# A change to a kernel

A Trainium2 kernel in raw Bass. Each change is traced through the code before it is run; then its result is given, and at the end why.

## The inputs

From the reference program:

~~~python
D_MODEL = 1024
BATCH = 1
SEQ = 512
DEPTH = 1
PLE_DIM = 256
D_FF = 2816
N_HEADS = 8
N_KV_HEADS = 2
HEAD_DIM = 64
HEADS_PER_GROUP = N_HEADS // N_KV_HEADS
NSA_WIDTH = N_HEADS * HEAD_DIM
KV_WIDTH = N_KV_HEADS * HEAD_DIM
S5_WIDTH = D_MODEL - NSA_WIDTH
S5_GROUP = 16
S5_GROUPS = S5_WIDTH // S5_GROUP
S5_STATE = 64
CMP_LEN = 32
CMP_STRIDE = 16
CMP_HIDDEN = 256
SEL_BLOCK = 64
SEL_TOPK = 16
WINDOW = 512
Q_BLOCK = 128
ROPE_THETA = 10000.0
RMS_EPS = 1e-6
NEG = -1e30
BIG = 1e9
IN_COLS = NSA_WIDTH + 6 * KV_WIDTH + 3 * N_HEADS + S5_WIDTH
DEPTH_2 = 2
D_RG = D_MODEL
RG_HEADS = 8
RG_HEAD_DIM = D_RG // RG_HEADS
D_ML = D_MODEL
ML_HEADS = 4
ML_HEAD_DIM = D_ML // ML_HEADS
D_MIX = D_RG + D_ML
D_IN = 2 * D_RG + 3 * D_ML
CONV_WIDTH = 4
RG_C = 8.0
ML_CHUNK = 128
EPS = 1e-6
_drawn_inputs = setup_inputs
def setup_inputs(seed=0):
    out = dict(first_inputs(seed))
    for name, value in second_inputs(seed + 1).items():
        if name != "x":
            out[name + "_2"] = value
    return out
def setup_inputs(seed=0):
    import zlib
    import numpy as np
    out = dict(_drawn_inputs(seed))
    spreads = {}
    factors = {'norm_ffn1': 2.755,
     'norm_mix': 3.773,
     'cmp_pe_k': 8.0,
     'cmp_pe_v': 3.057,
     's5_a_re': 64.0,
     's5_a_im': 2.874,
     's5_log_dt': 2.899,
     's5_b_re': 4.05,
     's5_b_im': 4.067,
     's5_c_re': 4.102,
     's5_c_im': 4.021,
     's5_b_glu': 8.0,
     'norm_ffn2': 3.112,
     'norm_ple': 6.803,
     'norm_g_2': 8.0,
     'rg_conv_b_2': 5.302,
     'rg_w_a_2': 2.871,
     'rg_b_a_2': 23.766,
     'rg_b_x_2': 8.0,
     'ml_conv_b_2': 8.0,
     'ml_w_if_2': 8.0,
     'ml_norm_g_2': 8.0,
     'final_g_2': 8.15}
    for name, (base, spread) in spreads.items():
        noise = np.random.default_rng([zlib.crc32(name.encode()), seed]).standard_normal(out[name].shape)
        drawn = base * np.exp(spread * noise) if base else spread * noise
        out[name] = jnp.asarray(drawn.astype(out[name].dtype))
    for name, factor in factors.items():
        out[name] = (out[name] * factor).astype(out[name].dtype)
    return out
~~~

## The kernel

This version passes the check below. Parts that the changes do not touch are left out, as marked.

~~~python
from contextlib import ExitStack
import numpy as np
import concourse.bass as bass
from concourse import mybir
ALU = mybir.AluOpType
ACT = mybir.ActivationFunctionType
F32 = mybir.dt.float32
F32R = mybir.dt.float32r
AXX = mybir.AxisListType.X
P = 128
T = 512
KD = 8
NEG = -1e30
EPS = 1e-6
VEC_COLS = [
    ("norm_ffn1", 8), ("norm_mix", 8), ("norm_ffn2", 8), ("norm_ple", 8), ("norm_final", 8),
    ("a_re", 16), ("a_im", 16), ("log_dt", 16), ("s5_d", 4), ("b_glu", 4), ("pe_k", 16), ("pe_v", 16),
# ... lines 18 to 26 left out
CONST_COLS = [("cos", T), ("sin", T), ("ident", P), ("ones", P), ("rot", P), ("causal", P),
              ("cneg", 128), ("c01", 128), ("sel_i", P), ("sel_f", P)]
# ... lines 29 to 31 left out
    CONST_AT[_name] = (_n, _w)
    _n += _w
NCONST = _n
def adas(half, i):
    if half == 0:
        return 2 if i >= 10 else 0
    return 0 if i > 10 else 3 if i < 8 else 2
def out2_order():
    return [(m, c) for c in range(2) for m in range(5)] + [(m, c) for m in range(5, 8) for c in range(2)]
def plan():
    out = []
    def ffn(z):
        for half in range(2):
            for mi in range(11):
                out.extend(("w13" + z, (half * 11 + mi) * 2 + x, 1024, True) for x in range(2))
# ... lines 47 to 54 stand in the diff
    out.extend(("w_pg", m, 1024, True) for m in range(8))
    for l in range(2):
        for part in (0, 2, 1):
            out.extend(("w_in2", 40 * l + 8 * part + m, 1024, True) for m in range(8))
        out.extend(("ml_wqk", 4 * l + c, 1024, False) for c in range(4))
        out.extend(("ml_wv", 2 * l + c, 1024, False) for c in range(2))
        out.extend(("ml_wvT", 2 * l + c, 1024, False) for c in range(2))
        out.extend(("w_in2", 40 * l + 8 * part + m, 1024, True) for part in (3, 4) for m in range(8))
        out.extend(("w_out2", 16 * l + 2 * m + c, 1024, True) for m, c in out2_order())
    return out
class Queue:
    def __init__(self, sem):
        self.sem, self.n, self.ops, self.seen = sem, 0, [], {}
    def wait(self, *tokens):
        for t in tokens:
            if t is None:
                continue
            if isinstance(t, list):
# ... lines 73 to 78 left out
    def __call__(self, fn, *tokens, sig=True):
        self.wait(*tokens)
        if sig:
# ... lines 82 to 87 left out
    def last(self):
        return (self.sem, self.n)
def program(nc, D, out):
    ctx = ExitStack()
    with ctx:
# ... lines 93 to 105 left out
        HNH, HNL = tiles_(sb("HNH", KD * T, F32R)), tiles_(sb("HNL", KD * T, F32R))
        HX = place("HX", at_hn, 2 * KD * T)
        TMPf = sb("TMP", 4 * T)
        TMP = tiles_(TMPf)
        SQf = sb("SQ", 2 * T)
        SQ = tiles_(SQf)
        ACC = sb("ACC", T)[:, :]
        RSf = sb("RS", 2 * T)
        RS, RR = RSf[:, 0:T], RSf[:, T:2 * T]
        CONST = sb("CONST", NCONST)
# ... lines 116 to 118 left out
        TOK = sb("TOK", 8)[:, :]
# ... lines 120 to 123 left out
        NSLOT, SLOT = 3, 1408
        RAW = sb("RAW", NSLOT * SLOT)
        NW = 3
        WHI, WLO = sb("WHI", NW * SLOT, F32R), sb("WLO", NW * SLOT, F32R)
# ... lines 128 to 130 left out
        PS = [ctx.enter_context(nc.psum_tensor(f"PS{b}", [P, T], F32)) for b in range(8)]
        def const(name):
            a, w = CONST_AT[name]
            return CONST[:, a:a + w]
        def vec(name, i=None, n=1):
            a, w = VEC_AT[name]
            return VEC[:, a:a + w] if i is None else VEC[:, a + i:a + i + n]
        COS, SIN, IDENT, ONES, ROT = (const(n) for n in ("cos", "sin", "ident", "ones", "rot"))
# ... lines 139 to 148 left out
        def fetch():
# ... lines 150 to 153 left out
            src = D[name] if i is None else D[name][i]
# ... lines 155 to 157 left out
            sp.ops.append(lambda e: e.dma_start(raw, src).then_inc(slot_sem[s], 16))
            tok = (slot_sem[s], 16 * (k // NSLOT + 1))
# ... lines 160 to 165 left out
            hi, lo = WHI[:, w * SLOT:w * SLOT + n], WLO[:, w * SLOT:w * SLOT + n]
            th = A(act, hi, raw, ACT.Copy, tok, w_free[w])
            tl = TT(dve, lo, raw, hi.bitcast(F32), ALU.subtract, th)
# ... lines 169 to 189 left out
        def chunk(name, i, shape):
            raw, s, tok = ask(name, i, False)
            return shaped(raw, shape), s, tok
# ... lines 193 to 195 left out
        def wchunk(name, i, k, m=P):
            hi, lo, w, th, tl = ask(name, i, True)
            return shaped(hi, (k, m)), shaped(lo, (k, m)), w, th, tl
        def wrelease(w, *tokens):
            w_free[w] = list(tokens)
            ahead()
        own = [0]
        def load(dst, src, q=sp, *tokens):
            s = sem(f"s_ld{own[0]}")
            own[0] += 1
            q.wait(*tokens)
            q.ops.append(lambda e: e.dma_start(dst, src).then_inc(s, 16))
            return (s, 16)
        banks = [(b, []) for b in range(7)]
        STAT = PS[7]
        def take():
            b, tokens = banks.pop(0)
            pe.wait(*tokens)
            return b
        def give(b, *tokens):
            banks.append((b, list(tokens)))
        def mm(o, l, r, start=True, stop=True, *tokens, sig=False):
            return pe(lambda e: e.matmul(o, l, r, start=start, stop=stop, skip_group_check=True), *tokens, sig=sig)
        def tr(o, i, ident, *tokens, sig=False):
            return pe(lambda e: e.transpose(o, i, ident), *tokens, sig=sig)
# ... lines 221 to 226 left out
        def dense3(o, w, xh, xl, xt, off=0, n=None, start=True, stop=True):
            hi, lo, _, th, tl = w
# ... lines 229 to 235 left out
        def A(q, o, i, f, *tokens, **kw):
            return q(lambda e: e.activation(o, i, f, **kw), *tokens)
        def TT(q, o, a, b, op, *tokens):
            return q(lambda e: e.tensor_tensor(o, a, b, op), *tokens)
        def TS(q, o, a, s1, s2, op0, op1, *tokens):
            if op1 is None:
                return q(lambda e: e.tensor_scalar(o, a, s1, None, op0), *tokens)
            return q(lambda e: e.tensor_scalar(o, a, s1, s2, op0, op1), *tokens)
        def STT(o, a, s, b, op0, op1, *tokens):
            return dve(lambda e: e.scalar_tensor_tensor(out=o, in0=a, scalar=s, in1=b, op0=op0, op1=op1), *tokens)
        def RECIP(o, i, *tokens):
            return dve(lambda e: e.reciprocal(o, i), *tokens)
        def bc(ap, axis, shape):
            return ap.unsqueeze(axis).to_broadcast(shape)
        M_, A_, S_ = ALU.mult, ALU.add, ALU.subtract
        def everyone():
            return [pe.last, act.last, dve.last, pool.last]
        def ar(at, *shape):
            n = int(np.prod(shape))
            assert at + n <= NAR, (at, shape)
            v = AR[:, at:at + n]
            if len(shape) == 2:
                v = v.rearrange("p (a b) -> p a b", b=shape[1])
            if len(shape) == 3:
                v = v.rearrange("p (a b c) -> p a b c", b=shape[1], c=shape[2])
            return v
        t_vec = load(VEC[:, :], D["vecs"])
        t_xs = [load(H[:, 2 * c:2 * c + 2, :], D["xT"][:, 2 * c:2 * c + 2, :], act) for c in range(4)]
        t_const = load(CONST[:, :], D["consts"], act)
# ... lines 265 to 269 left out
        def square(k, acc, tok, scale=1.0):
# ... lines 271 to 285 left out
        def rstd_fast(dst, tokens_, n, ready, free, x=None):
# ... lines 287 to 294 left out
            d2 = RECIP(s2, s1, a)
            for j in range(4):
                t2 = mm(PS[b][:, P * j:P * j + P], TOK[:, 4 + j:5 + j].to_broadcast([P, P]), IDENT, True, True, d2, sig=j == 3)
# ... lines 298 to 339 left out
        tmp_free = [[], [], [], []]
        HIDHk, HIDLk = [HIDH[:, k, :] for k in range(11)], [HIDL[:, k, :] for k in range(11)]
        def ffn(w13, w2, xt, post, pre=None, side=lambda half, i: None):
            hid_free = pre
            for half in range(2):
                hidt = []
                for mi in range(11):
                    bs = []
# ... lines 348 to 379 left out
                hid_free = t
# ... lines 381 to 385 left out
        CpR, CpI = ar(6144, 16, 32), ar(6656, 16, 32)
# ... lines 387 to 393 left out
        def s5_params():
            dt, x, th, k, r, cs, sn, t1, t2, arr, aii, br, bi, den = (sm(i) for i in range(14))
# ... lines 396 to 450 left out
            while d < P:
                sh = [P, 16, d]
# ... lines 453 to 455 left out
                cw, sw = c1_.to_broadcast(sh), s1_.to_broadcast(sh)
                for o, (x1, x2), op in ((TC, (cw, sw), S_), (TSN, (sw, cw), A_)):
# ... lines 458 to 461 left out
                yield
            s5_ready.append(t)
        def softplus_neg(dst, x):
            y, z, z2, acc, t1 = (LA[:, 16 * i:16 * i + 16] for i in range(5))
            t = A(act, y, x, ACT.Abs, t_vec, dve.last)
            t = A(act, y, y, ACT.Exp, t, scale=-1.0)
            t = TS(dve, z, y, 2.0, None, A_, None, t)
            t = RECIP(z, z, t)
            t = TT(dve, z, z, y, M_, t)
            t = TT(dve, z2, z, z, M_, t)
            t = TS(dve, acc, z2, 1.0 / 19, 1.0 / 17, M_, A_, t)
            for n in (15, 13, 11, 9, 7, 5, 3, 1):
                t = TT(dve, acc, acc, z2, M_, t)
                t = TS(dve, acc, acc, 1.0 / n, None, A_, None, t)
            t = TT(dve, acc, acc, z, M_, t)
            t = TS(dve, t1, x, -1.0, 0.0, M_, ALU.max, t)
            return STT(dst, acc, 2.0, t1, M_, A_, t)
# ... lines 479 to 483 left out
        s5_ready = []
        params = s5_params()
        ca_ready = []
        def side(half, i):
            if half == 0 and i < 10:
                next(params, None)
                next(params, None)
            if (half, i) == (0, 9):
                ada_start(s5_ready)
                t = softplus_neg(CA, vec("rg_lam"))
                ca_ready.append(TS(dve, CA, CA, -8.0, None, M_, None, t))
            for _ in range(adas(half, i)):
                ada()
        xt_mix = [None] * KD
# ... lines 498 to 504 stand in the diff
        GT, GX = ar(18432, 4, 24), ar(18528, 4, 24)
        CM, CS = ar(18624, 32), ar(18656, 32)
        HIDc = ar(18688, 2, 64)
        KCC = ar(18816, 64)
        VC = ar(18880, 128)
        ST4 = ar(19008, 7, 4)
# ... lines 511 to 523 stand in the diff
                w = wchunk("w_inA", c, 8)
                b = take()
                t = dense3(PS[b][:, :], w, HNHk, HNLk, xt_mix)
                wrelease(w[2], t)
                yield b, t, need_rs()
        tiles = w_in_tiles()
        ut = []
        for m in range(4):
            b, t, r = next(tiles)
            a = TT(dve, U[:, m, :], PS[b][:, :], RS, M_, t, r, t_pre)
            give(b, a)
            ut.append(a)
        b = take()
        for j in range(4):
            t = tr(PS[b][:, P * j:P * j + P], RS[:, P * j:P * j + P], IDENT, r, t_const, sig=j == 3)
        t_rt = A(act, RT, PS[b][:, :].rearrange("p (j x) -> p j x", j=4)[:, :, 0], ACT.Copy, t, t_pre)
        give(b, t_rt)
        ot = [None] * 8
# ... lines 542 to 548 stand in the diff
            def tables(t16):
                return bc(TC[:, t16, :], 1, [P, 4, P]), bc(TSN[:, t16, :], 1, [P, 4, P])
            def drive(b, j):
                t16 = 2 * b + j
                y4, rows = t16 // 4, slice(32 * (t16 % 4), 32 * (t16 % 4) + 32)
                bR = take()
# ... lines 555 to 565 stand in the diff
                give(bR, d4)
                give(bI, d3)
                e1 = TT(pool, vr, vr, t1, A_, d1, d2)
                e2 = TT(pool, vi, vi, t2, S_, d3, d4)
                temp_free[k1], temp_free[k2] = [e1], [e2]
                return e1, e2
            def scan(b, c, vt, carry):
                cols = slice(P * c, P * c + P)
# ... lines 574 to 586 stand in the diff
                TT(dve, E2[:, 0, :], li_, se, M_)
                t = TT(dve, E2[:, 1, :], li_, ce, M_)
# ... lines 589 to 595 stand in the diff
                d1 = TT(pool, f4(t1), f4(vr), s4, M_, sc, temp_free[k1])
                d2 = TT(pool, f4(t2), f4(vi), s4, M_, temp_free[k2])
                d3 = TT(pool, f4(vr), f4(vr), c4, M_, d1)
                d4 = TT(pool, f4(vi), f4(vi), c4, M_, d2)
                def add():
                    e1 = TT(dve, vr, vr, t2, S_, d3)
                    e2 = TT(dve, vi, vi, t1, A_, d4)
                    temp_free[k1], temp_free[k2] = [e2], [e1]
                    return e1, e2
                return add
            def read(b, done):
                nonlocal bY
                y4 = b // 2
                if b % 2 == 0:
                    bY = take()
                for j in range(2):
# ... lines 612 to 643 stand in the diff
        s5g = s5()
        def s5_step(n=1):
            for _ in range(n):
                next(s5g, None)
# ... lines 648 to 787 stand in the diff
            K_ = KSL if kind == 1 else KW
            b = take()
            t = mm(PS[b][:, 0:nk], Q[r, i, P * qt:P * qt + P], K_[r, 0:nk], True, True,
                   kt["ksl"], kt["kw"], qt_[i], sig=True)
            u = unit[0] % 4
            unit[0] += 1
            st = ST4[:, u, :]
            d = TT(dve, PS[b][:, nk - P:nk], PS[b][:, nk - P:nk], const("causal"), A_, t)
            d = dve(lambda e: e.tensor_reduce(st[:, 0:1], PS[b][:, 0:nk], AXX, ALU.max, negate=True), d, p_free[u])
            a = A(act, PB[:, u, 0:nk], PS[b][:, 0:nk], ACT.Exp, d, p_free[u], bias=st[:, 0:1], accum_out=st[:, 1:2])
            give(b, a)
            def scale():
                d = RECIP(st[:, 2:3], st[:, 1:2], a)
                d = TT(dve, st[:, 3:4], st[:, 2:3], GT[:, qt, 8 * kind + 2 * i + hf:8 * kind + 2 * i + hf + 1], M_, d, gt)
                return TS(dve, PB[:, u, 0:nk], PB[:, u, 0:nk], st[:, 3:4], None, M_, None, d)
            return u, scale
        def flip(i, kind, qt, hf, u, tok):
            b = take()
# ... lines 806 to 853 stand in the diff
        sg = []
        for m in range(4):
            w, s, wt = chunk("w_glu", m, (4, P))
            b = take()
            t = dense(PS[b][:, :], [w[:, k, :] for k in range(4)], [U[:, k, :] for k in range(4)], wt, ot[4:8])
            release(s, t)
            a = A(act, TMP[:, m, :], PS[b][:, :], ACT.Sigmoid, t, tmp_free[m], bias=vec("b_glu", m))
            give(b, a)
            sg.append(a)
        for m in range(4):
            ot[4 + m] = TT(dve, U[:, m, :], U[:, m, :], TMP[:, m, :], M_, sg[m], t)
            tmp_free[m] = [ot[4 + m]]
        att_done = everyone()
        xt = [None] * KD
        post = next_norm("norm_ffn2", xt, lambda: att_done)
        rhs = [Q[:, i, :] for i in range(4)] + [U[:, i, :] for i in range(4)]
        for m in range(KD):
            w, s, wt = chunk("w_out", m, (8, P))
            b = take()
            t = dense(PS[b][:, :], [w[:, k, :] for k in range(8)], rhs, wt, ot)
# ... lines 874 to 878 left out
        WP = ar(0, 2, 1024)
        PT_ = ar(2048, 2, T)
        t_wp = load(AR[:, 0:2048], D["w_ple"], sp, att_done)
        t_p = load(PT_, D["pT"], sp)
        ffn("w13b", "w2b", xt, next_norm("norm_ple", xt_ple, lambda: x13[0]), pre=[t, att_done])
        ACC2 = ar(3072, T)
        for m in range(KD):
            b2 = take()
            t2 = dense(PS[b2][:, :], [WP[:, k, P * m:P * m + P] for k in range(2)], [PT_[:, k, :] for k in range(2)], t_wp, [t_p] * 2)
            w = wchunk("w_pg", m, 8)
            b = take()
            t = dense3(PS[b][:, :], w, HNHk, HNLk, xt_ple)
            wrelease(w[2], t)
            r = need_rs()
            q = m % 4
            d = TT(dve, TMP[:, q, :], PS[b][:, :], RS, M_, r, t, tmp_free[q])
# ... lines 895 to 910 left out
        t2 = colsum(ACC2, tb)
# ... lines 912 to 919 left out
        for l in range(2):
# ... lines 921 to 960 left out
            RX, IX, CX = Q2, K2, XC
# ... lines 962 to 968 left out
            pend = []
# ... lines 970 to 990 left out
            for m in range(8):
# ... lines 992 to 999 left out
                p1 = TT(pool, IX[:, hh, :], IX[:, hh, :], CX[:, hh, :], M_, itk[hh], ct[hh])
                q = hh % 4
                th = A(act, TMP[:, q, :], RX[:, hh, :], ACT.Tanh, rt[hh], t_ca, tmp_free[q], scale=ca)
                a = A(act, RX[:, hh, :], RX[:, hh, :], ACT.Exp, th, scale=ca)
                a2 = A(act, CX[:, hh, :], RX[:, hh, :], ACT.Square, a, p1, t_g)
# ... lines 1005 to 1008 left out
            for hh in range(8):
                d, p1, a = ax[hh]
                a2 = A(act, CX[:, hh, :], CX[:, hh, :], ACT.Sqrt, d, scale=-1.0)
# ... lines 1012 to 1031 left out
            for z, (dst, lst) in enumerate(((Q2, qtk), (K2, ktk))):
                for c in range(2):
                    w, s, wt = chunk("ml_wqk", 4 * l + 2 * z + c, (4, 256))
# ... lines 1035 to 1046 left out
            for c in range(2):
                w, s, wt = chunk("ml_wv", 2 * l + c, (4, 256))
# ... lines 1049 to 1059 left out
            for c in range(2):
                w, s, wt = chunk("ml_wvT", 2 * l + c, (4, 256))
# ... lines 1062 to 1182 left out
            RH = XR
# ... lines 1184 to 1187 left out
            for m in range(8):
# ... lines 1189 to 1200 left out
                d2 = STT(Q2[:, m, :], Q2[:, m, :], vec("ml_norm_g", 8 * l + m), RH[:, h, :], M_, M_, r)
                normed.append(TT(dve, Q2[:, m, :], Q2[:, m, :], K2[:, m, :], M_, d2, d))
            proj_done = t
            tmp_free = [[ts] for _ in range(4)]
            sq_free[:] = [ts, ts]
            for m in range(8):
                hi = A(act, HNH[:, m, :], Q2[:, m, :], ACT.Copy, normed[m], proj_done)
# ... lines 1208 to 1224 left out
        r1, _ = rstd_fast(RS, [ACC], 1024.0, [ta], None)
# ... lines 1226 to 1244 left out
def _tiles(w, mc):
    k, m = w.shape
    return np.ascontiguousarray(w.reshape(k // P, P, m // mc, mc).transpose(2, 1, 0, 3).reshape(m // mc, P, -1))
def _cols(v):
    return v.reshape(-1, P).T
def _consts():
# ... lines 1251 to 1256 left out
    c["sin"] = np.concatenate([-sin, sin, -sin, sin], 0)
# ... lines 1258 to 1262 left out
    tok = np.arange(4)[None, :, None] * P + i[:, None, None]
    end = np.arange(32)[None, None, :] * 16 + 31
    ok = (end <= tok) & (np.arange(32)[None, None, :] < 31)
    c["cneg"] = np.where(ok, 0.0, NEG).reshape(P, 128)
    c["c01"] = ok.astype(np.float32).reshape(P, 128)
    for z, n in enumerate(("sel_i", "sel_f")):
        s = np.zeros((P, P))
        for h in range(4):
            s[4 * z + h, 32 * h] = 1.0
        c[n] = s
    return np.ascontiguousarray(np.concatenate([c[n] for n, _ in CONST_COLS], 1).astype(np.float32))
def _layout(I):
    f = np.float32
    A = {}
    A["xT"] = np.ascontiguousarray(I["x"][0].T.reshape(8, P, T).transpose(1, 0, 2))
    A["pT"] = np.ascontiguousarray(I["p"][0, 0].T.reshape(2, P, T).transpose(1, 0, 2))
    for z, n in (("a", "ffn1"), ("b", "ffn2")):
        w1, w3 = (_tiles(I[f"{n}_w{k}"][0], P) for k in (1, 3))
        A["w13" + z] = np.ascontiguousarray(np.stack([w1, w3], 1).reshape(44, P, 1024))
        w2 = I[f"{n}_w2"][0]
        A["w2" + z] = np.concatenate([_tiles(w2[1408 * k:1408 * k + 1408], P) for k in range(2)], 0)
    perm = np.concatenate([h * 64 + np.arange(64) for i in range(4) for h in (i, 4 + i)])
# ... lines 1285 to 1294 stand in the diff
    for n in ("wk1", "wv1"):
        a = I["cmp_" + n][0]
        A[n] = np.concatenate([_tiles(a[512 * k:512 * k + 512], 256) for k in range(4)], 0)
    bc = np.zeros((P, 2048), f)
    for z, n in enumerate(("s5_b_re", "s5_b_im")):
        b = I[n][0]
        for g in range(32):
            y4, j, g2 = g // 8, (g % 8) // 2, g % 2
            bc[32 * j + 16 * g2:32 * j + 16 * g2 + 16, 512 * z + P * y4 + 64 * g2:512 * z + P * y4 + 64 * g2 + 64] = b[g].T
    for z, n in enumerate(("s5_c_re", "s5_c_im")):
        c = I[n][0]
        for g in range(32):
            t, g2 = g // 2, g % 2
            at = 1024 + 512 * z + 32 * t + 16 * g2
            bc[64 * g2:64 * g2 + 64, at:at + 16] = c[g].T
    A["s5_bc"] = bc
    A["w_glu"] = _tiles(I["s5_w_glu"][0], P)
    wo = I["w_out"][0]
    A["w_out"] = _tiles(np.concatenate([wo[:512][perm], wo[512:]], 0), P)
    A["w_pg"] = _tiles(I["w_ple_gate"][0], P)
    A["w_ple"] = _tiles(I["w_ple"][0], 1024)[0]
    A["c"] = np.ascontiguousarray(I["c_2"].reshape(1024))
    wa = np.concatenate([I["w_ada_2"][l].T.reshape(24, P, 1024) for l in range(2)], 0)
    A["w_ada"] = np.ascontiguousarray(wa)
    A["w_in2"] = np.concatenate([_tiles(I["w_in_2"][l], P) for l in range(2)], 0)
    A["rg_w"] = np.ascontiguousarray(np.stack([np.concatenate(
# ... lines 1321 to 1323 left out
    A["ml_wqk"] = np.ascontiguousarray(np.concatenate([heads4(I[n][l]) for l in range(2) for n in ("ml_w_q_2", "ml_w_k_2")]))
    A["ml_wv"] = np.ascontiguousarray(np.concatenate([heads4(I["ml_w_v_2"][l]) for l in range(2)]))
    A["ml_wvT"] = np.ascontiguousarray(np.concatenate([heads4(I["ml_w_v_2"][l].transpose(0, 2, 1)) for l in range(2)]))
    A["w_if"] = np.ascontiguousarray(np.stack([I["ml_w_if_2"][l].reshape(24, P, 8).transpose(1, 0, 2).reshape(P, 192) for l in range(2)]))
    A["w_out2"] = np.concatenate([_tiles(I["w_out_2"][l], P).reshape(8, P, 2, 1024).transpose(0, 2, 1, 3).reshape(16, P, 1024)
                                  for l in range(2)], 0)
    two = lambda a: np.concatenate([_cols(a[l]) for l in range(2)], 1)
    conv = lambda a: np.concatenate([_cols(a[l, i]) for l in range(2) for i in range(4)], 1)
# ... lines 1332 to 1346 left out
def kernel(**inputs):
    import concourse.bacc as bacc
    from concourse.bass_utils import run_bass_kernel_spmd
    I = {k: np.asarray(v) for k, v in inputs.items()}
    nc = bacc.Bacc("TRN2", target_bir_lowering=False, num_devices=1)
    arrays, D = {}, {}
    for name, a in _layout(I).items():
        arrays[f"in_{name}"] = a
        D[name] = nc.dram_tensor(f"in_{name}", a.shape, mybir.dt.from_np(a.dtype), kind="ExternalInput").ap()
# ... lines 1356 to 1360 left out
~~~

## The check

Each version is built for the chip and then run in the instruction-level simulator with its race detector on. The run must end, and the outputs must be finite and agree with the reference within bounds. A version can fail by a data race, a semaphore race, a deadlock, NaN or inf, wrong values, a read of memory that it has not written, or a refusal by the build. The simulator fills memory that was never written with NaN and refuses most reads of bytes that still belong to an earlier tile.

## Change 1, to the kernel above

~~~diff
--- before.py
+++ after.py
@@ -47,8 +47,9 @@
             out.extend(("w2" + z, half * 8 + m, 1408, True) for m in range(8))
     ffn("a")
     out.extend(("w_inA", c, 1024, True) for c in range(12))
-    out.extend((f"w_inV{z}", None, 1024 + 192 * z, True) for z in range(2))
-    out.extend((n, c, 1024, False) for n in ("wk1", "wv1") for c in range(4))
+    out.extend(("wk1", c, 1024, False) for c in range(4))
+    out.extend(("w_inV", z, 1120, True) for z in range(2))
+    out.extend(("wv1", c, 1024, False) for c in range(4))
     out.extend(("w_glu", m, 512, False) for m in range(4))
     out.extend(("w_out", m, 1024, False) for m in range(8))
     ffn("b")
@@ -498,7 +499,11 @@
         ffn("w13a", "w2a", xt, next_norm("norm_mix", xt_mix, lambda: x13[0]), side=side)
         t_s5, t_ca = s5_ready[0], ca_ready[0]
         t_pre = everyone()
-        V_ = [[ar(at_v, 2, T) for at_v in pair] for pair in ((9216, 10240), (11264, 12288), (5120, 19456))]
+        V_ = [[ar(at_v, 2, T) for at_v in pair] for pair in ((9216, 10240), (11264, 12288))]
+        XAp = ar(5120, 2, T)
+        XBp = ar(19456, 16, 2, 31)
+        CEf = ar(5120, 1024)
+        CE = CEf.rearrange("p (a b c) -> p a b c", b=8, c=32)
         Q = ar(13312, 4, T)
         KC, KSL, KW, VCT = (AR[:, 15360 + T * i:15360 + T * (i + 1)] for i in range(4))
         VT = ar(17408, 4, 256)
@@ -511,13 +516,9 @@
         E1, E2, E3 = ar(19040, 2, 2), ar(19048, 2, 2), ar(19056, 2, 2)
         RT = ar(19064, 4)
         WK2, WV2 = ar(19072, 2, 128), ar(19328, 2, 64)
-        PT = HX[:, 0:4096].rearrange("p (h k t) -> p h k t", h=2, k=4)
-        XBp = HX[:, 0:1984].rearrange("p (s i g c) -> p s i g c", s=2, i=16, g=2)
-        PB = HX[:, 4096:6144].rearrange("p (a t) -> p a t", t=T)
-        XAp = HX[:, 4096:5120].rearrange("p (g t) -> p g t", t=T)
-        CEf = HX[:, 6144:7168]
-        CE = CEf.rearrange("p (a b c) -> p a b c", b=8, c=32)
-        PTC = HX[:, 7168:8192].rearrange("p (a b) -> p a b", b=T)
+        PTb = [HX[:, 2048 * i:2048 * i + 2048].rearrange("p (k t) -> p k t", t=T) for i in range(3)] + [TMP]
+        PB = HX[:, 6144:8192].rearrange("p (a t) -> p a t", t=T)
+        PTC = [KC, VCT]
         t_wg = load(AR[:, 19072:19456], D["small_w"], act, t_pre)
         def w_in_tiles():
             for c in range(12):
@@ -542,7 +543,7 @@
         def s5():
             temps = [SQ[:, 0, :], SQ[:, 1, :], RR, ACC]
             temp_free = [[sq_free[0], sq_free[1], acc_free[0]] for _ in range(4)]
-            c_done = [None] * 3
+            c_done = [None] * 2
             bY = None
             def f4(x):
                 return x.rearrange("p (c t) -> p c t", t=P)
@@ -555,11 +556,11 @@
                 tR = mm(PS[bR][:, :], SBr[rows, y4, :], U[rows, y4, :], True, True, ut[y4], t_sb, sig=True)
                 bI = take()
                 tI = mm(PS[bI][:, :], SBi[rows, y4, :], U[rows, y4, :], True, True, sig=True)
-                vr, vi = V_[b % 3][0][:, j, :], V_[b % 3][1][:, j, :]
+                vr, vi = V_[b % 2][0][:, j, :], V_[b % 2][1][:, j, :]
                 c4, s4 = tables(t16)
                 k1, k2 = 2 * j, 2 * j + 1
                 t1, t2 = temps[k1], temps[k2]
-                d1 = TT(dve, f4(vr), f4(PS[bR][:, :]), c4, M_, tR, c_done[b % 3], t_s5, t_pre)
+                d1 = TT(dve, f4(vr), f4(PS[bR][:, :]), c4, M_, tR, c_done[b % 2], t_s5, t_pre)
                 d2 = TT(dve, f4(t1), f4(PS[bI][:, :]), s4, M_, tI, temp_free[k1])
                 d3 = TT(dve, f4(vi), f4(PS[bI][:, :]), c4, M_)
                 d4 = TT(dve, f4(t2), f4(PS[bR][:, :]), s4, M_, temp_free[k2])
@@ -574,13 +575,13 @@
                 for j in range(2):
                     rho = RHO[:, 2 * b + j:2 * b + j + 1].to_broadcast([P, P])
                     for z in range(2):
-                        v = V_[b % 3][z][:, j, cols]
+                        v = V_[b % 2][z][:, j, cols]
                         ini = 0.0 if c == 0 else E3[:, z, j:j + 1]
                         sc = dve(lambda e, v=v, rho=rho, ini=ini: e.tensor_tensor_scan(
                             out=v, data0=rho, data1=v, initial=ini, op0=M_, op1=A_), vt[j][z], carry)
                 if c == 3:
                     return sc, None
-                lr_, li_ = V_[b % 3][0][:, :, P * c + P - 1], V_[b % 3][1][:, :, P * c + P - 1]
+                lr_, li_ = V_[b % 2][0][:, :, P * c + P - 1], V_[b % 2][1][:, :, P * c + P - 1]
                 ce, se = TC[:, 2 * b:2 * b + 2, P - 1], TSN[:, 2 * b:2 * b + 2, P - 1]
                 TT(dve, E1[:, 0, :], lr_, ce, M_, sc)
                 TT(dve, E1[:, 1, :], lr_, se, M_)
@@ -589,7 +590,7 @@
                 TT(dve, E3[:, 0, :], E1[:, 0, :], E2[:, 0, :], S_, t)
                 return sc, TT(dve, E3[:, 1, :], E1[:, 1, :], E2[:, 1, :], A_)
             def back(b, j, sc):
-                vr, vi = V_[b % 3][0][:, j, :], V_[b % 3][1][:, j, :]
+                vr, vi = V_[b % 2][0][:, j, :], V_[b % 2][1][:, j, :]
                 c4, s4 = tables(2 * b + j)
                 k1, k2 = 2 * j, 2 * j + 1
                 t1, t2 = temps[k1], temps[k2]
@@ -612,32 +613,29 @@
                     t16 = 2 * b + j
                     r = 32 * (t16 % 4)
                     o = PS[bY][r:r + 32, :]
-                    mm(o, CpR[:, t16, :], V_[b % 3][0][:, j, :], True, False, done[j][0])
-                    tY = mm(o, CpI[:, t16, :], V_[b % 3][1][:, j, :], False, True, done[j][1], sig=True)
-                c_done[b % 3] = tY
+                    mm(o, CpR[:, t16, :], V_[b % 2][0][:, j, :], True, False, done[j][0])
+                    tY = mm(o, CpI[:, t16, :], V_[b % 2][1][:, j, :], False, True, done[j][1], sig=True)
+                c_done[b % 2] = tY
                 if b % 2:
                     ot[4 + y4] = STT(U[:, y4, :], U[:, y4, :], vec("s5_d", y4), PS[bY][:, :], M_, A_, tY)
                     give(bY, ot[4 + y4])
             vt, adds = {}, {}
             for b in range(-1, 9):
-                carry = None
-                for c in range(4) if 0 <= b < 8 else (2,):
-                    if c == 2:
-                        done = [add() for add in adds.pop(b - 1, ())]
-                        if done:
-                            yield
-                        if b + 1 < 8:
-                            vt[b + 1] = []
-                            for j in range(2):
-                                vt[b + 1].append(drive(b + 1, j))
-                                yield
-                        if done:
-                            read(b - 1, done)
-                            yield
-                    if 0 <= b < 8:
-                        sc, carry = scan(b, c, vt[b], carry)
+                carry = sc = None
+                for c in range(4 if 0 <= b < 8 else 0):
+                    sc, carry = scan(b, c, vt[b], carry)
+                    yield
+                if b >= 1:
+                    done = [add() for add in adds.pop(b - 1)]
+                    yield
+                    read(b - 1, done)
+                    yield
+                if b + 1 < 8:
+                    vt[b + 1] = []
+                    for j in range(2):
+                        vt[b + 1].append(drive(b + 1, j))
                         yield
-                if 0 <= b < 8:
+                if sc is not None:
                     adds[b] = [back(b, j, sc) for j in range(2)]
             sq_free[0] = temp_free[0] + temp_free[1]
             sq_free[1] = acc_free[0] = sq_free[0] + temp_free[2] + temp_free[3]
@@ -648,140 +646,160 @@
         def rope(b, t, dst, scale, q):
             a = STT(TMP[:, q, :], PS[b][:, :], scale, RS, M_, M_, t, r, tmp_free[q])
             give(b, a)
-            b2 = take()
-            t2 = mm(PS[b2][:, :], ROT, TMP[:, q, :], True, True, a, t_const, sig=True)
-            p1 = TT(pool, dst, TMP[:, q, :], COS, M_, a, t_pre)
-            d = TT(dve, TMP[:, q, :], PS[b2][:, :], SIN, M_, t2, p1)
-            give(b2, d)
-            d2 = TT(pool, dst, dst, TMP[:, q, :], A_, d)
-            tmp_free[q] = [d2]
-            return d2
-        s5_step(2)
-        qt_, kt = [], {}
-        names = [("q", 0), ("q", 1), ("q", 2), ("q", 3), ("kc", KC), ("ksl", KSL), ("kw", KW), ("vc", VCT)]
-        pend = None
-        for i, (nm, dst) in enumerate(names):
-            b, t, r = next(tiles)
-            if pend is not None:
-                pend()
-            s5_step(3)
-            if nm == "vc":
-                a = TT(dve, VCT, PS[b][:, :], RS, M_, t, r, t_pre)
-                give(b, a)
-                kt["vc"] = a
-                pend = None
-            elif nm == "q":
-                def pend(b=b, t=t, m=dst, i=i):
-                    qt_.append(rope(b, t, Q[:, m, :], 0.125, i % 4))
-            else:
-                def pend(b=b, t=t, d=dst, nm=nm, i=i):
-                    kt[nm] = rope(b, t, d, 1.0, i % 4)
-        vtt = [None] * 4
-        for z in range(2):
-            hi, lo, wi, th, tl = wchunk(f"w_inV{z}", None, 8, P + 24 * z)
-            for tt in range(4):
-                b = take()
-                o = PS[b][:, 0:P + 24 * z]
-                for k in range(8):
-                    xh, xl = HNH[:, k, P * tt:P * tt + P], HNL[:, k, P * tt:P * tt + P]
-                    mm(o, xh, hi[:, k, :], k == 0, False, th, xt_mix[k][0])
-                    mm(o, xh, lo[:, k, :], False, False, tl)
-                    t = mm(o, xl, hi[:, k, :], False, k == 7, xt_mix[k][1], sig=k == 7)
-                vtt[tt] = A(act, VT[:, tt, P * z:P * z + P], PS[b][:, 0:P], ACT.Copy, t, t_rt, t_pre, scale=RT[:, tt:tt + 1])
-                a2 = vtt[tt]
-                if z:
-                    a2 = A(act, GX[:, tt, :], PS[b][:, P:P + 24], ACT.Copy, t, scale=RT[:, tt:tt + 1])
-                give(b, a2)
-                s5_step(2)
-            wrelease(wi, t)
-        t_z = t
-        gt = A(act, GT, GX, ACT.Sigmoid, a2)
-        xa_free = None
-        hid_free = None
-        kc_t = vc_t = None
-        for z, (src, tok, pe_name, wname) in enumerate((("kc", kt["kc"], "pe_k", "wk1"), ("vc", kt["vc"], "pe_v", "wv1"))):
-            srct = KC if z == 0 else VCT
+            def rest():
+                b2 = take()
+                t2 = mm(PS[b2][:, :], ROT, TMP[:, q, :], True, True, a, t_const, sig=True)
+                p1 = TT(pool, dst, TMP[:, q, :], COS, M_, a, t_pre)
+                d = TT(dve, TMP[:, q, :], PS[b2][:, :], SIN, M_, t2, p1)
+                give(b2, d)
+                d2 = TT(pool, dst, dst, TMP[:, q, :], A_, d)
+                tmp_free[q] = [d2]
+                return d2
+            return rest
+        xa = [None]
+        xbt, xb_free, hidc_free, cmp_t = {}, [None], [None], {}
+        def pairs_of(z):
+            src, tok = (KC, kt["kc"]) if z == 0 else (VCT, kt["vc"])
             lt = []
             for g in range(2):
-                lt.append(load(XAp[0:64, g, :], srct[64 * g:64 * g + 64, :], act, tok, xa_free, t_z))
-                lt.append(load(XAp[64:128, g, 0:T - 1], srct[64 * g:64 * g + 64, 1:T], act))
+                lt.append(load(XAp[0:64, g, :], src[64 * g:64 * g + 64, :], act, tok, xa[0], t_pre))
+                lt.append(load(XAp[64:128, g, 0:T - 1], src[64 * g:64 * g + 64, 1:T], act))
+            return lt
+        def positions(z, lt):
             for g in range(2):
                 for a_ in range(2):
                     v = XAp[:, g, :].rearrange("p (c r two) -> p r c two", r=8, two=2)[:, :, a_:a_ + 31, 0]
-                    xa_free = TT(dve, XBp[:, z, 8 * a_:8 * a_ + 8, g, :], v,
-                                 bc(vec(pe_name, 8 * a_, 8), 2, [P, 8, 31]), A_, lt, t_z)
-            s5_step(2)
+                    xa[0] = TT(dve, XBp[:, 8 * a_:8 * a_ + 8, g, :], v,
+                               bc(vec(("pe_k", "pe_v")[z], 8 * a_, 8), 2, [P, 8, 31]), A_, lt, xb_free[0], t_pre)
+            xbt[z] = xa[0]
+        def compress(z):
             bs = [take(), take()]
             for c in range(4):
-                w, s, wt = chunk(wname, c, (4, 256))
+                w, s, wt = chunk(("wk1", "wv1")[z], c, (4, 256))
                 for mt in range(2):
                     for i in range(4):
                         ii = 4 * c + i
                         t = mm(PS[bs[mt]][:, 0:62], w[:, i, P * mt:P * mt + P],
-                               XBp[:, z, ii, :, :].rearrange("p g c -> p (g c)"), ii == 0, ii == 15, wt, xa_free, sig=i == 3)
+                               XBp[:, ii, :, :].rearrange("p g c -> p (g c)"), ii == 0, ii == 15, wt, xbt[z], sig=i == 3)
                 release(s, t)
+            xb_free[0] = t
             for mt in range(2):
-                hc = A(act, HIDc[:, mt, 0:62], PS[bs[mt]][:, 0:62], ACT.Gelu_apprx_tanh, t, hid_free, t_pre)
+                hc = A(act, HIDc[:, mt, 0:62], PS[bs[mt]][:, 0:62], ACT.Gelu_apprx_tanh, t, hidc_free[0], t_pre)
                 give(bs[mt], hc)
-            b = take()
+            def rest():
+                b = take()
+                if z == 0:
+                    for mt in range(2):
+                        t = mm(PS[b][:, 0:62], WK2[:, mt, :], HIDc[:, mt, 0:62], mt == 0, mt == 1, hc, t_wg, sig=mt == 1)
+                    cmp_t[z] = A(act, KCC[:, 0:62], PS[b][:, 0:62], ACT.Copy, t, t_pre)
+                else:
+                    for g in range(2):
+                        for mt in range(2):
+                            t = mm(PS[b][0:31, 64 * g:64 * g + 64], HIDc[:, mt, 31 * g:31 * g + 31], WV2[:, mt, :],
+                                   mt == 0, mt == 1, hc, t_wg, sig=mt == 1)
+                    cmp_t[z] = A(act, VC[0:31, :], PS[b][0:31, 0:128], ACT.Copy, t, t_pre)
+                give(b, cmp_t[z])
+                hidc_free[0] = t
+            return rest
+        s5_step(2)
+        qt_, kt = [], {}
+        names = [("kc", KC), ("vc", VCT), ("ksl", KSL), ("kw", KW), ("q", 0), ("q", 1), ("q", 2), ("q", 3)]
+        pend = []
+        def turn():
+            nm, rest = pend.pop(0)
+            t = rest()
+            if nm == "q":
+                qt_.append(t)
+            else:
+                kt[nm] = t
+            return nm
+        for i, (nm, dst) in enumerate(names):
+            b, t, r = next(tiles)
+            if nm == "vc":
+                kt["vc"] = TT(dve, VCT, PS[b][:, :], RS, M_, t, r, t_pre)
+                give(b, kt["vc"])
+            else:
+                pend.append((nm, rope(b, t, Q[:, dst, :] if nm == "q" else dst, 0.125 if nm == "q" else 1.0, i % 4)))
+            if (nm == "vc" or len(pend) > 1) and turn() == "kc":
+                lt = pairs_of(0)
+            if i == 3:
+                positions(0, lt)
+                lt = pairs_of(1)
+            s5_step(2)
+        rest = compress(0)
+        positions(1, lt)
+        turn()
+        vtt = [None] * 4
+        bs = [take() for _ in range(4)]
+        for z in range(2):
+            hi, lo, wi, th, tl = wchunk("w_inV", z, 4, 280)
+            for tt in range(4):
+                o = PS[bs[tt]][:, 0:280]
+                for k in range(4):
+                    kk = 4 * z + k
+                    xh, xl = HNH[:, kk, P * tt:P * tt + P], HNL[:, kk, P * tt:P * tt + P]
+                    mm(o, xh, hi[:, k, :], kk == 0, False, th, xt_mix[kk][0])
+                    mm(o, xh, lo[:, k, :], False, False, tl)
+                    t = mm(o, xl, hi[:, k, :], False, kk == 7, xt_mix[kk][1], sig=k == 3)
+                if z:
+                    vtt[tt] = A(act, VT[:, tt, :], PS[bs[tt]][:, 0:256], ACT.Copy, t, t_rt, t_pre, scale=RT[:, tt:tt + 1])
+                    a2 = A(act, GX[:, tt, :], PS[bs[tt]][:, 256:280], ACT.Copy, t, scale=RT[:, tt:tt + 1])
+                    give(bs[tt], a2)
+                s5_step()
+            wrelease(wi, t)
             if z == 0:
-                for mt in range(2):
-                    t = mm(PS[b][:, 0:62], WK2[:, mt, :], HIDc[:, mt, 0:62], mt == 0, mt == 1, hc, t_wg, sig=mt == 1)
-                kc_t = A(act, KCC[:, 0:62], PS[b][:, 0:62], ACT.Copy, t, t_pre)
-                give(b, kc_t)
-            else:
-                for g in range(2):
-                    for mt in range(2):
-                        t = mm(PS[b][0:31, 64 * g:64 * g + 64], HIDc[:, mt, 31 * g:31 * g + 31], WV2[:, mt, :],
-                               mt == 0, mt == 1, hc, t_wg, sig=mt == 1)
-                vc_t = A(act, VC[0:31, :], PS[b][0:31, 0:128], ACT.Copy, t, t_pre)
-                give(b, vc_t)
-            hid_free = t
-            s5_step(2)
-        cneg = const("cneg").rearrange("p (q c) -> p q c", c=32)
-        c01 = const("c01").rearrange("p (q c) -> p q c", c=32)
-        cet = []
-        for qt in range(4):
-            ce = CE[:, qt, :, :].rearrange("p (i f) c -> p f i c", f=2)
-            for hf in range(2):
-                b = take()
-                r = slice(64 * hf, 64 * hf + 64)
-                for i in range(4):
-                    t = mm(PS[b][:, 32 * i:32 * i + 31], Q[r, i, P * qt:P * qt + P], KCC[r, 31 * hf:31 * hf + 31],
-                           True, True, qt_[i], kc_t, sig=i == 3)
-                v = PS[b][:, 0:128].rearrange("p (h c) -> p h c", c=32)[:, :, 0:31]
-                d = TT(dve, ce[:, hf, :, 0:31], v, bc(cneg[:, qt, 0:31], 1, [P, 4, 31]), A_, t, t_z)
-                give(b, d)
-        CEa = CEf.rearrange("p (a c) -> p a c", c=32)[:, :, 0:31]
-        sh = [P, 32, 31]
-        t = dve(lambda e: e.tensor_reduce(CM, CEa, AXX, ALU.max), d)
-        t = TT(dve, CEa, CEa, bc(CM, 2, sh), S_, t)
-        t = A(act, CEa, CEa, ACT.Exp, t)
-        for qt in range(4):
-            t2 = TT(dve, CE[:, qt, :, 0:31], CE[:, qt, :, 0:31], bc(c01[:, qt, 0:31], 1, [P, 8, 31]), M_, t)
-        t = dve(lambda e: e.tensor_reduce(CS, CEa, AXX, A_), t2)
-        t = TS(dve, CS, CS, 1e-30, None, ALU.max, None, t)
-        t = RECIP(CS, CS, t)
-        CS4 = CS.rearrange("p (q h) -> p q h", h=8)
-        t = TT(dve, CS4, CS4, GT[:, :, 0:8], M_, t, gt)
-        ce_t = TT(dve, CEa, CEa, bc(CS, 2, sh), M_, t)
-        s5_step(2)
-        xb_done = pe.last
-        pt_free = [[xb_done], [xb_done]]
-        ptc_free = [None, None]
-        p_free = [[xa_free] for _ in range(4)]
+                rest()
+        t_z = t
+        rest = compress(1)
+        gt = A(act, GT, GX, ACT.Sigmoid, a2)
+        ce_t = [None]
+        def weigh():
+            cneg = const("cneg").rearrange("p (q c) -> p q c", c=32)
+            c01 = const("c01").rearrange("p (q c) -> p q c", c=32)
+            for qt in range(4):
+                ce = CE[:, qt, :, :].rearrange("p (i f) c -> p f i c", f=2)
+                for hf in range(2):
+                    b = take()
+                    r = slice(64 * hf, 64 * hf + 64)
+                    for i in range(4):
+                        t = mm(PS[b][:, 32 * i:32 * i + 31], Q[r, i, P * qt:P * qt + P], KCC[r, 31 * hf:31 * hf + 31],
+                               True, True, qt_[i], cmp_t[0], sig=i == 3)
+                    v = PS[b][:, 0:128].rearrange("p (h c) -> p h c", c=32)[:, :, 0:31]
+                    d = TT(dve, ce[:, hf, :, 0:31], v, bc(cneg[:, qt, 0:31], 1, [P, 4, 31]), A_, t, xa[0])
+                    give(b, d)
+                yield
+            CEa = CEf.rearrange("p (a c) -> p a c", c=32)[:, :, 0:31]
+            sh = [P, 32, 31]
+            t = dve(lambda e: e.tensor_reduce(CM, CEa, AXX, ALU.max), d)
+            t = TT(dve, CEa, CEa, bc(CM, 2, sh), S_, t)
+            t = A(act, CEa, CEa, ACT.Exp, t)
+            yield
+            for qt in range(4):
+                t2 = TT(dve, CE[:, qt, :, 0:31], CE[:, qt, :, 0:31], bc(c01[:, qt, 0:31], 1, [P, 8, 31]), M_, t)
+            t = dve(lambda e: e.tensor_reduce(CS, CEa, AXX, A_), t2)
+            t = TS(dve, CS, CS, 1e-30, None, ALU.max, None, t)
+            t = RECIP(CS, CS, t)
+            yield
+            CS4 = CS.rearrange("p (q h) -> p q h", h=8)
+            t = TT(dve, CS4, CS4, GT[:, :, 0:8], M_, t, gt)
+            ce_t[0] = TT(dve, CEa, CEa, bc(CS, 2, sh), M_, t)
+        pt_free = [[t_z], [t_z], [t_z], list(tmp_free)]
+        ptc_free = [xa[0], xa[0]]
+        p_free = [[t_z] for _ in range(4)]
         unit = [0]
         bOs = {}
         def compressed(i):
             for hf in range(2):
                 b = take()
                 for qt in range(4):
-                    t = tr(PS[b][0:31, P * qt:P * qt + P], CE[:, qt, 2 * i + hf, 0:31], IDENT, ce_t, t_const, sig=qt == 3)
-                a = A(act, PTC[0:31, hf, :], PS[b][0:31, :], ACT.Copy, t, ptc_free[hf], t_z)
+                    t = tr(PS[b][0:31, P * qt:P * qt + P], CE[:, qt, 2 * i + hf, 0:31], IDENT, ce_t[0], t_const, sig=qt == 3)
+                a = A(act, PTC[hf][0:31, :], PS[b][0:31, :], ACT.Copy, t, ptc_free[hf])
                 give(b, a)
                 yield
-                ptc_free[hf] = mm(PS[bOs[i]][64 * hf:64 * hf + 64, :], VC[0:31, 64 * hf:64 * hf + 64], PTC[0:31, hf, :],
-                                  False, True, a, vc_t, sig=True)
+                ptc_free[hf] = mm(PS[bOs[i]][64 * hf:64 * hf + 64, :], VC[0:31, 64 * hf:64 * hf + 64], PTC[hf][0:31, :],
+                                  False, True, a, cmp_t[1], sig=True)
+            ot[i] = A(act, Q[:, i, :], PS[bOs[i]][:, :], ACT.Copy, ptc_free[0], ptc_free[1])
+            give(bOs[i], ot[i])
         def scores(i, kind, qt, hf):
             nk = P * (qt + 1)
             r = slice(64 * hf, 64 * hf + 64)
@@ -806,48 +824,48 @@
             for kb in range(qt + 1):
                 t = tr(PS[b][:, P * kb:P * kb + P], PB[:, u, P * kb:P * kb + P], IDENT, tok, sig=kb == qt)
             p_free[u] = [t]
-            a = A(act, PT[:, hf, 0:qt + 1, P * qt:P * qt + P],
-                  PS[b][:, 0:P * (qt + 1)].rearrange("p (k t) -> p k t", t=P), ACT.Copy, t, pt_free[hf])
+            n = 2 * (kind % 2) + hf
+            a = A(act, PTb[n][:, 0:qt + 1, P * qt:P * qt + P],
+                  PS[b][:, 0:P * (qt + 1)].rearrange("p (k t) -> p k t", t=P), ACT.Copy, t, pt_free[n])
             give(b, a)
             return a
         def values(i, kind, hf, a):
-            if i not in bOs:
-                bOs[i] = take()
+            n = 2 * (kind % 2) + hf
             for kb in range(4):
+                if i not in bOs:
+                    bOs[i] = take()
                 t = mm(PS[bOs[i]][64 * hf:64 * hf + 64, P * kb:T], VT[:, kb, P * (kind - 1) + 64 * hf:P * (kind - 1) + 64 * hf + 64],
-                       PT[:, hf, kb, P * kb:T], kind == 1 and kb == 0, False, a, vtt[kb], sig=kb == 3)
-            pt_free[hf] = [t]
-        scaled, turned, todo = [], [], []
+                       PTb[n][:, kb, P * kb:T], kind == 1 and kb == 0, False, a, vtt[kb], sig=True)
+                if kb == 3:
+                    pt_free[n] = [t]
+                yield
+            if kind == 2 and hf == 1:
+                yield from compressed(i)
+        scaled, turned, closing = [], [], []
         work = [(i, kind, qt, hf) for i in range(4) for kind in (1, 2) for qt in range(4) for hf in range(2)]
-        closing = []
-        for x in work + [None] * 6:
+        side_work = weigh()
+        for n, x in enumerate(work + [None] * 3):
             if x is not None:
                 scaled.append((x,) + scores(*x))
+            if n == 1:
+                rest()
             if len(scaled) > 1 or x is None and scaled:
                 y, u, scale = scaled.pop(0)
                 turned.append((y, u, scale()))
             if len(turned) > 2 or x is None and turned:
                 y, u, tok = turned.pop(0)
-                todo.append((y, flip(*y, u, tok)))
-            if len(todo) > 1 or x is None and todo:
-                (i, kind, qt, hf), a = todo.pop(0)
+                (i, kind, qt, hf), a = y, flip(*y, u, tok)
                 if qt == 3:
-                    values(i, kind, hf, a)
-                    if kind == 2 and hf == 1:
-                        closing.append((i, compressed(i)))
-            if closing:
-                i, c = closing[0]
-                if next(c, 0) == 0:
-                    closing.pop(0)
-                    ot[i] = A(act, Q[:, i, :], PS[bOs[i]][:, :], ACT.Copy, ptc_free[0], ptc_free[1])
-                    give(bOs[i], ot[i])
+                    closing.append(values(i, kind, hf, a))
+            if closing and next(closing[0], 0) == 0:
+                closing.pop(0)
+            if n > 1:
+                next(side_work, None)
             s5_step()
-        while closing:
-            i, c = closing.pop(0)
+        for c in closing:
             for _ in c:
                 pass
-            ot[i] = A(act, Q[:, i, :], PS[bOs[i]][:, :], ACT.Copy, ptc_free[0], ptc_free[1])
-            give(bOs[i], ot[i])
+        tmp_free = [[x for y in pt_free for x in y] for _ in range(4)]
         s5_step(100)
         for m in range(4):
             ot[4 + m] = A(act, U[:, m, :], U[:, m, :], ACT.Gelu_apprx_tanh, ot[4 + m])
@@ -1285,10 +1303,10 @@
     heads = [h for i in range(4) for h in (i, 4 + i)]
     w = I["w_in"][0]
     part = lambda k: w[:, 512 + 128 * k:640 + 128 * k]
-    A["w_inA"] = _tiles(np.concatenate([w[:, 1304:1816], w[:, perm], part(0), part(2), part(4), part(1)], 1), P)
+    A["w_inA"] = _tiles(np.concatenate([w[:, 1304:1816], part(0), part(1), part(2), part(4), w[:, perm]], 1), P)
     wg = w[:, 1280:1304].reshape(1024, 8, 3)[:, heads, :].transpose(0, 2, 1).reshape(1024, 24)
-    A["w_inV0"] = _tiles(part(3), P)[0]
-    A["w_inV1"] = _tiles(np.concatenate([part(5), wg], 1), P + 24)[0]
+    wv = np.concatenate([part(3), part(5), wg], 1)
+    A["w_inV"] = np.concatenate([_tiles(wv[512 * z:512 * z + 512], 280) for z in range(2)], 0)
     wk2 = I["cmp_wk2"][0]
     A["small_w"] = np.ascontiguousarray(np.concatenate(
         [_tiles(np.concatenate([wk2, wk2], 1), P)[0], _tiles(I["cmp_wv2"][0], 64)[0]], 1))
~~~

### Trace

1. Hunks in order.
- `plan`: order becomes wk1, `w_inV` 0..1 (1120 columns each), wv1.
- `V_` drops to two pairs; `XAp` and `CEf` go to AR 5120..6144, `XBp` to AR 19456..20448.
- `PTb` is three HX blocks plus `TMP`; `PB` is HX 6144..8192; `PTC` reuses `KC`, `VCT`.
- `s5`: `b % 3` becomes `b % 2` in `c_done`, `drive`, `scan`, `back`, `read`; the driver loop is reordered.
- `rope` splits into a head and `rest`; new `pairs_of`, `positions`, `compress`, `turn`, `weigh`; the V projection holds four banks, 280 columns wide.
- `flip` and `values` use four PT buffers; `values` becomes a generator chained to `compressed`; `tmp_free` is rebuilt.
- `_layout`: `w_inA` reordered, `w_inV` merged.

2. Space and layout. `XBp` is 16·2·31 = 992 wide and ends at 20448, below the old end 19456+1024 = 20480. The slot holds 1408, and 4·280 = 1120 fits. `w_inA` after U is part 0, 1, 2, 4, q, which matches `names` kc, vc, ksl, kw, q0..q3. `wv` is 128+128+24 = 280 columns, and rows 512z + 128k match `kk = 4 * z + k`. `VT[:, tt, 0:256]` gets parts 3 and 5, as before. The fp32r matmul width 280 is even and under 512. Weight requests run wk1, w_inV0, w_inV1, wv1, as in `plan`.

3. S5 slots. b=-1: drive(0), two yields. b=0: four scans, drive(1) into slot 1, back(0). b=1: scans, adds(0), read(0) sets `c_done[0]`, drive(2) into slot 0 with `d1` waiting on `c_done[0]`. That token is `tY`, the last matmul over both j and both parts, and the Trainium skill, PSUM page, states that matmuls complete in program order. `d3` has no token but sits behind `d1`'s wait on the same queue. b=8: adds(7), read(7), no drive. The slot reuse is closed by `c_done[b % 2]`.

4. S5 temps. back(b) writes `temps` on pool and add(b) reads them one trip later. Does a drive overwrite them in between? After back(b) come the scans of b+1, which use E1..E3, then adds(b), and only then drive(b+2), waiting on `temp_free` = `[e2]`, `[e1]`. back(b) follows drive(b+1) and its first lines wait on `temp_free[k1]`, `temp_free[k2]`. No overwrite precedes the read.

5. Rope pipeline. i=0: pend=[kc]. i=1: vc written, `turn()` gives "kc", `pairs_of(0)`. i=2: pend=[ksl]. i=3: kw appended, turn ksl, `positions(0)`, `pairs_of(1)`. i=4..7 turn kw, q0, q1, q2, and the final `turn()` gives q3. TMP index i%4 is reused four trips later, after its `rest` set `tmp_free[q]`: q=0 freed at i=1 and reused at i=4; q=3 freed at i=4 and reused at i=7. `rest` reads its own `a`, `q`, `dst`, so nothing rebinds.

6. `XAp`, `XBp`. The loads of `pairs_of(1)` wait on `xa[0]`, the last dve token of `positions(0)`; three earlier `TT` on the same FIFO queue also read `XAp`, covered as in the removed `xa_free`, by the cumulative count. The second load of each pair follows the wait on the act queue. The view reads t = 16c+2r with c ≤ 31, at most 510, so the unwritten column 511 of rows 64:128 is not read. `positions(1)` waits on `xb_free[0]`, set by `compress(0)` just before it. `compress(1)` waits on `xbt[1]`.

7. `CE` over `XAp`. The `weigh` writes wait on `xa[0]`, now the last `positions(1)` op, which waited on all four loads. Column 31 of each CE group holds old data but every read is `0:31`. `HIDc`: `rest()` of compress(0) runs at z=0 and sets `hidc_free` before compress(1). `cmp_t[1]` is set at n=1, before `compressed`.

8. Banks. Seven exist. During V: four held, `bY` one, `rest` one, `drive` takes two but gives both inside one step. Peak is at most 4+1+2 = 7, and `take` finds seven: at the `take` of `bs` at most `bY` is out. `bY` is taken at read(even b) and given at read(odd b). `rest()` takes one with four out. Each `take` waits on tokens of ops already issued, so no cycle forms. Interleaved S5 matmuls use other banks, so no `start` clears an open V group.

9. Attention schedule. Work item x is scored at n=x, scaled at x+1, flipped at x+3. With x = 16i + 8(kind−1) + 2qt + hf, the qt=3 items are 6, 7, 14, 15, flipped at n = 9, 10, 17, 18. values(0,1,0) steps at n=9..12 and pops at 13; (0,1,1) runs 14..17 and pops at 18; (0,2,0) runs 19..22, pop 23; (0,2,1) runs 24..27, `compressed` yields at 28, 29, finishes at 30.

10. Does a flip overwrite a PT buffer before its readers are issued? `2 * (kind % 2) + hf` gives kind 1 buffers 2, 3 and kind 2 buffers 0, 1.
- Buffer 2: read to n=12, rewritten by item 16 at n=19.
- Buffer 3: read to n=17, rewritten by item 17 at n=20.
- Buffer 0: read to n=22, rewritten by item 24 at n=27.
- Buffer 1: kb=3 is issued at n=27, setting `pt_free[1]`; item 25 flips at n=28.
The i=0 period holds by one trip.

11. Drift. The four generators take 5+5+5+7 = 22 trips per 16-trip period, so the lag grows. For i=1 they are appended at 25, 26, 33, 34 but start at 31: (1,1,0) runs kb0..3 at n=31..34, and buffer 2 is rewritten by item 32 at n=35, safe by one. (1,1,1) runs kb0..3 at n=36..39, and item 33 flips at n=36, before the `closing` step of that trip.

12. Following n=36. The act copy writes `PTb[3][:, 0:1, 0:128]` with i=2 probabilities, waiting on `pt_free[3]`, which is still the n=17 token. Then values(1,1,1) kb=0 reads `PTb[3][:, 0, 0:T]` waiting only on `a`, the flip of item 23 at n=26, and `vtt[0]`. Does pe otherwise wait on that copy? The copy waits on this trip's transposes, and between them and the matmul pe has no `take`, since `bOs[1]` exists from n=31. The write and the read are unordered. Later trips repeat it: item 35 writes `[:, 0:2, 128:256]` at n=38, after kb=1 read it at n=37, with no token on that matmul in `pt_free[3]`, though its transposes do follow it on pe.

13. Remainder. `ce_t[0]` is set by `weigh` at n=8 (yields at n=2..7), before n=28. Initial `pt_free` is `t_z` for HX and the rope tokens for `TMP`. `PTC` writes wait on `xa[0]`, after the loads from `KC` and `VCT`. The `Q[:, i]` write follows its scores. With three trailing `None` trips, `turned` holds 30, 31 after n=32 pops, and drains at n=33, 34.

14. Weighing. The lag in step 11 is fixed in program order, so the unordered act write and pe read of `TMP` at n=36 occur on every schedule. Wrong values would follow, but they show only at the end, and the race detector should stop the run at that pair first. The forecast is a data race.

Verdict before the run: it fails with a data race (chance of passing: 3 in 100).

### Result

The version failed with a data race.

~~~text
RaceCondition: Single-core race (core 0)
WRITE(TMP_53) without proper synchronization with prior op READ(TMP_53) which is PE instruction #2293, but this WRITE is only synchronized with PE instructions through #2292.
Prior Instruction I-10019 :  PE Matmult out=[dt.float32@PS1_set+32768:[[512, 64], [1, 512]]] in=[dt.float32@TMP_53_set:[[2048, 128], [1, 512]], dt.float32@AR_63_set+17472:[[20800, 128], [1, 64]]] start_tensor_calc=True stop_tensor_calc=False tile_size=(128, 64) tile_position=(0, 64)  update:S[s_pe]++1
Current Instruction I-1254 : ACT Activation wait:S[s_pe]>=258 out=[dt.float32@TMP_53_set:[[2048, 128], [1, 128]]] in=[dt.float32@PS5_set:[[512, 128], [1, 128]], 0, 1, 0] func=ActivationFunctionType.Copy  update:S[s_act]++1
~~~

## Trying a fix

Steps 11 and 12 found it. The prior read, PE #2293, takes `TMP` from column 0 with weights at AR 17472: kb=0 of a kind-1, hf=1 group. The current write, the 128-column ACT copy, waits only for `s_pe` 258, PE through #2292. The repair must bound the lag of `closing`.

~~~diff
--- before.py
+++ after.py
@@ -858,6 +858,7 @@
                 if qt == 3:
                     closing.append(values(i, kind, hf, a))
-            if closing and next(closing[0], 0) == 0:
-                closing.pop(0)
+            for _ in range(min(len(closing), 2)):
+                if next(closing[0], 0) == 0:
+                    closing.pop(0)
             if n > 1:
                 next(side_work, None)
~~~

With up to two steps a trip, kb=3 of the four groups is issued by n = 16i+11, 16i+15, 16i+19 and 16i+23, before the rewriting flips at 16i+19, 16i+20, 16i+27 and 16i+28. Each flip then waits on its current readers. `bOs[0]` is given at n=25 and `bOs[1]` taken at n=26, so no further bank is held. `ce_t[0]` exists from n=8. What remains is a hidden fault after n=36; the S5 generator is then nearly spent, so that risk is modest. Chance of passing: 88 in 100.

The patched version passed the check.

The run confirms that the race at `TMP` is gone and that no other fault stops the check; the patched version was not run on a chip. The patch cures the fault: each rewrite now waits on its buffer's latest readers. It gives up the limit of one `closing` step per trip where two groups wait. Order still rests on trip counts; issuing all four `kb` in one step of `values` should mend it too (not run).

## Why change 1 failed

The rule: the copy of a flip must be ordered after the matmuls that still need the bytes it overwrites in `PTb[n]`. The code carries that order in `pt_free[n] = [t]`, which `values` sets after its reads. Before the change `values` issued all four `kb` in one call, so the token was renewed in the trip that called it.

A chip would be harmed. The Trainium skill, "Trainium Architecture — The Big Picture", states that engines are unordered without a semaphore, so the matmul can read probabilities of `i` 2 (not run).

The trace in hindsight. The forecast was right. Steps 11 and 12 decided it, and their trips recount correctly.

Step 12, "Later trips repeat it: item 35", gives a false example. That copy waits on transposes issued after the `kb` 1 matmul, and `kb` 2 reads other bytes. A real repeat is item 41, which overwrites `PTb[1]` at trip 44, before its `kb` 0 read at trip 46 (not run). The patched version removes that lag too.

Step 13, "`turned` holds 30, 31 after n=32", is false. With 64 items it holds 62, 63 after trip 64 and drains at 65 and 66.

Step 6's "cumulative count" rested on left-out `Queue` lines.

To carry over. When a consumer becomes a generator stepped once per trip and sets the buffer's free token late, count its steps against the producer's period over several periods. Check that the token is renewed before each rewrite of the buffer, or that another wait orders the rewrite after the reads of the same bytes.
